# A change to a kernel

A Trainium2 kernel in Tile. Each change is traced through the code before it is run; then its result is given, and at the end why.

## The inputs

From the reference program:

~~~python
D_MODEL = 1024
BATCH = 1
SEQ = 1024
DEPTH = 2
CTX_LEN = 256
GRID_W = 64
N_MIXERS = 3
EPS = 1e-6
D_FF = 4 * D_MODEL
ATTN_HEADS = 8
ATTN_HD = D_MODEL // ATTN_HEADS // 2
ATTN_VD = 2 * ATTN_HD
QK_COLS = ATTN_HEADS * 2 * ATTN_HD
V_COLS = ATTN_HEADS * ATTN_VD
Q_BLOCK = 128
ROPE_BASE = 10000.0
S5_GROUP = 16
S5_GROUPS = D_MODEL // S5_GROUP
S5_STATE = 64
S5_CHUNK = 128
LRU_BW = 256
LRU_WIDTH = ((4 * D_MODEL // 3 + LRU_BW - 1) // LRU_BW) * LRU_BW
LRU_BLOCKS = LRU_WIDTH // LRU_BW
LRU_C = 8.0
CONV_W = 4
CONV_LEFT = 2
kernel_name = "hybrid_diffattn_s5_rglru_ctxprefix"
~~~

The reference program's inputs, by name, type and shape:

~~~text
x: float32 [1, 1024, 1024]
c: float32 [1, 1024]
ctx: float32 [1, 256, 1024]
c_ctx: float32 [1024]
ada_w: float32 [2, 1024, 6144]
ada_b: float32 [2, 6144]
norm_g: float32 [2, 4, 1024]
mlp_w1: float32 [2, 1024, 4096]
mlp_w2: float32 [2, 4096, 1024]
attn_w_qkv: float32 [1, 1024, 3072]
attn_w_o: float32 [1, 1024, 1024]
attn_lambda: float32 [1, 4, 64]
attn_subln: float32 [1, 128]
s5_a_re: float32 [1, 2, 64, 64]
s5_a_im: float32 [1, 2, 64, 64]
s5_b_re: float32 [1, 2, 64, 64, 16]
s5_b_im: float32 [1, 2, 64, 64, 16]
s5_c_re: float32 [1, 2, 64, 16, 64]
s5_c_im: float32 [1, 2, 64, 16, 64]
s5_log_dt: float32 [1, 2, 64]
s5_d: float32 [1, 1024]
s5_w_glu: float32 [1, 1024, 2048]
lru_w_in: float32 [0, 1024, 3072]
lru_conv_w: float32 [0, 4, 1536]
lru_conv_b: float32 [0, 1536]
lru_w_gate: float32 [0, 2, 2, 6, 256, 256]
lru_b_gate: float32 [0, 2, 2, 1536]
lru_a_param: float32 [0, 2, 1536]
lru_w_out: float32 [0, 1536, 1024]
~~~

## The kernel

This version passes the check below. Parts that the changes do not touch are left out, as marked.

~~~python
import numpy as np
import concourse.bass as bass
import concourse.tile as tile
from concourse import mybir
F32 = mybir.dt.float32
F32R = mybir.dt.float32r
I32 = mybir.dt.int32
AF = mybir.ActivationFunctionType
ALU = mybir.AluOpType
AX = mybir.AxisListType
KB = 256
EPS = 1e-6
# ... lines 13 to 46 left out
class Ring:
    def __init__(self, items):
        self.items, self.i = list(items), -1
    def next(self):
        self.i += 1
        return self.items[self.i % len(self.items)]
class Prog:
    def __init__(self, tc, I, out, dbg=None, stop=None):
        self.tc, self.nc, self.I, self.out = tc, tc.nc, I, out
# ... lines 56 to 58 left out
    def dma(self, out, in_):
        return self.nc.sync.dma_start(out=out, in_=in_)
# ... lines 61 to 66 left out
    def rv(self, off, *dims):
        return self.view(self.R, off, dims)
# ... lines 69 to 72 left out
    def bank(self, i, n=512):
        return self.PS[:, i * 512 : i * 512 + n]
# ... lines 75 to 81 left out
    def drain(self):
        while self.bg:
            self.step()
    def stages(self, fns, gap=None):
        at = max([self.epi_at] + [at + len(f) for at, f in self.epi]) if gap is None else self.epi_at
# ... lines 87 to 97 left out
    def mm3(self, out, ah, al, bh, bl, first, last, **kw):
        mm = self.nc.tensor.matmul
        mm(out, ah, bh, start=first, stop=False, **kw)
        mm(out, ah, bl, start=False, stop=False, **kw)
        mm(out, al, bh, start=False, stop=last, **kw)
# ... lines 103 to 115 left out
    def setup(self):
        nc, I = self.nc, self.I
# ... lines 118 to 124 left out
        rows, rows2, rows3 = self.fv(0, 128), self.fv(0.5, 128)[0:96], self.fv(1, 128)[0:64]
# ... lines 126 to 134 left out
        self.dma(rows[0:8, :], I["c"].rearrange("o (k p) -> (o k) p", p=128))
        self.dma(rows[8:16, :], I["c_ctx"].rearrange("(k p) -> k p", p=128))
        b = self.misc.next()
        nc.tensor.transpose(b[:, 0:16], rows[0:16, :], self.ident[0:16, 0:16])
# ... lines 139 to 188 left out
    def ada_half_load(self, ws, l, seg, half):
        c0 = 1024 * seg + 512 * half
        for kk, w in enumerate(ws):
            self.dma(w, self.I["ada_w"][l].rearrange("(k p) n -> p k n", p=128)[:, 2 * kk : 2 * kk + 2, c0 : c0 + 512])
# ... lines 193 to 218 left out
    def row_bc(self, dst, l, seg, m):
        self.dma(dst, self.rowd[l, seg, m].partition_broadcast(128))
# ... lines 221 to 237 left out
    G_TOK = (512, 512, 256)
# ... lines 239 to 243 left out
    def to_feature(self, tiles, A, B, hi, lo, banks, tmps, k, eng=None, act=False):
        nc = self.nc
        b = banks.next()
        n = 128 * len(tiles)
        for i, t in enumerate(tiles):
# ... lines 249 to 257 left out
    def v_norm(self, g):
        tiles = []
# ... lines 260 to 262 left out
        for x in xs:
            for sl in range(2):
                r = self.rms(x[:, sl], self.f0(4.5, 1024))
                self.nc.gpsimd.tensor_scalar(x[:, sl], x[:, sl], r, 1.0, ALU.mult, ALU.mult)
                tiles.append(x[:, sl])
        return tiles
    def phase_v(self):
        nc, I = self.nc, self.I
# ... lines 271 to 274 left out
        banks = [Ring([self.bank(i) for i in b]) for b in ((4, 6), (4, 6, 7), (4, 6, 7))]
        proj = Ring([self.bank(i) for i in range(4)])
        wr = [(self.rv(51 - 8 * i, 2, 512), self.rv(55 - 8 * i, 2, 512)) for i in range(4)]
        wt = [(hi[:, j], lo[:, j]) for hi, lo in wr for j in range(2)]
        wq = I["attn_w_qkv"][0].rearrange("(k p) n -> p k n", p=128)
        stg = Ring([self.rv(x, 2, 512) for x in (19, 23)])
# ... lines 281 to 289 left out
        def feature(g, k, eng=None):
            m = 1 if g == 2 else 0
            self.to_feature(tiles[g], A[:, m], B[:, m], self.hT[g][0], self.hT[g][1], banks[g], tmps[g], k, eng, k % 2 == 1)
        def product(b, g, i, k, ks=range(8)):
            hh, hl = (t[:, k, 128 * i : 128 * i + 128] for t in self.hT[g])
            self.mm3(b, hh, hl, wt[k][0], wt[k][1], k == ks[0], k == ks[-1])
        def out(b, nb, g, i):
            kt = (2 + 4 * g + i) if g < 2 else i
            s = stg.next()
            nc.scalar.activation(s[:, 0], b, AF.Copy)
            nc.vector.tensor_tensor(s[:, 1], b, s[:, 0].bitcast(F32), ALU.subtract)
            for h in range(2):
                self.dma(self.Vd[4 * nb : 4 * nb + 4, h, :, kt].rearrange("h p e -> p h e"),
                         s[:, h].bitcast(F32).rearrange("p (h e) -> p h e", h=4))
        tiles = [self.v_norm(0)]
        acc = self.bank(5)
        for half in range(2):
            for seg in (1, 0):
                self.ada_half(0, seg, half, self.bank(5 if seg else 7))
            kk = range(2 * half, 2 * half + 2)
            weights(load(self.raw, 0, kk), kk, [nc.vector if half else nc.gpsimd] * 2)
        self.raw = Ring([self.wv(4 * i, 1024) for i in range(3)])
        self.bg = [self.interleave([self.ada(0, seg, acc) for seg in (2, 3, 4)] + [self.rows_out(0, acc)],
                                   [self.s5_prep()])]
        bs = [proj.next() for _ in range(4)]
        for k in range(8):
            feature(0, k, nc.vector)
            for i in range(4):
                product(bs[i], 0, i, k)
        tiles.append(self.v_norm(1))
        for i in range(4):
            out(bs[i], 0, 0, i)
        for k in range(8):
            feature(1, k)
            self.step()
        tiles.append(self.v_norm(2))
        raws = load(Ring([self.f0(32.5, 1024), self.f0(36.5, 1024)]), 1, (3, 2))
        tok = [(g, i) for g in range(3) for i in range(len(self.G_TILES[g]))]
        for nb in range(2):
            for n, (g, i) in enumerate(tok[4 * (1 - nb) :]):
                if nb == 0 and n < 2:
                    for k in range(4 * n, 4 * n + 4):
                        feature(2, k)
                b = proj.next()
                ks = range(7, -1, -1) if (nb, n) in ((0, 5), (1, 0)) else range(8)
                for k in ks:
                    product(b, g, i, k, ks)
                if nb == 0 and n == 1:
                    raws += load(Ring([self.fv(0, 1024), self.fv(4, 1024)]), 1, (1, 0))
                elif nb == 0 and n == 5:
                    weights(raws, range(3, -1, -1), [None] * 4)
                out(b, nb, g, i)
                if nb and n == 1:
                    queries = self.b_start()
                if nb and n:
                    next(queries, None)
                self.step(6 if nb and n else 7)
        self.drain()
        for _ in queries:
            pass
    def proj_weights(self, h, T):
        wq = self.I["attn_w_qkv"][0].rearrange("(k p) n -> p k n", p=128)
        raw = shaped(self.raw.next(), (8, 128))
        self.dma(raw, wq[:, :, 1024 * T + 128 * h : 1024 * T + 128 * h + 128])
        wt = []
        def split(half):
            hi, lo = self.wr.next()
            self.split(hi, lo, raw[:, 4 * half : 4 * half + 4], self.nc.gpsimd)
            wt.extend((hi[:, j], lo[:, j]) for j in range(4))
            return wt
        return split
    def proj_group(self, h, T, g, wt):
        nc = self.nc
        n, c0 = self.G_TOK[g], (256, 768, 0)[g]
        b = self.qb.next()[:, 0:n]
        scale = 1.0 if T else -0.125
        t = slice(c0 - 256, c0 + 256)
        hT = self.hT[g]
        q, sw, qc, s = self.rq, self.rs, self.rc, self.stg[:, :, 0:n]
        def product(k):
# ... lines 370 to 378 stand in the diff
            out()
        def evac():
            nc.scalar.activation(q, b, AF.Copy, scale=scale)
            nc.vector.scalar_tensor_tensor(qc, b, scale, self.cosT[:, t], ALU.mult, ALU.mult)
            for j in range(4):
                self.dma(sw[32 * j : 32 * j + 32], q[32 * (j ^ 1) : 32 * (j ^ 1) + 32])
        def sine():
            nc.gpsimd.tensor_tensor(sw, sw, self.sinT[:, t], ALU.mult)
        def add():
            nc.vector.tensor_tensor(qc, qc, sw, ALU.add)
        def store():
            self.split(s[:, 0], s[:, 1], qc)
            out()
        return [product(k) for k in range(8)], [direct] if g == 2 else [evac, None, sine, add, store]
    def lam_setup(self):
        nc, I = self.nc, self.I
        t, pr = self.fv(0, 256), self.fv(1, 2, 64)
        self.dma(t, I["attn_lambda"].rearrange("o a b -> o (a b)").to_broadcast((128, 256)))
        t4 = shaped(t, (2, 2, 64))
        nc.vector.tensor_tensor(pr, t4[:, :, 0], t4[:, :, 1], ALU.mult)
        st = self.lamc = self.cst.tile([128, 12], F32, name="lamc")
        nc.vector.tensor_reduce(st[:, 0:2], pr, AX.X, ALU.add)
        nc.scalar.activation(st[:, 2:4], st[:, 0:2], AF.Exp)
        nc.scalar.activation(st[:, 4:6], st[:, 2:4], AF.Ln)
        nc.vector.tensor_tensor(st[:, 4:6], st[:, 0:2], st[:, 4:6], ALU.subtract)
        nc.vector.tensor_scalar(st[:, 4:6], st[:, 4:6], 1.0, None, ALU.add)
        nc.vector.tensor_tensor(st[:, 2:4], st[:, 2:4], st[:, 4:6], ALU.mult)
        nc.vector.tensor_tensor(st[:, 6:7], st[:, 3:4], st[:, 2:3], ALU.subtract)
        nc.vector.tensor_scalar(st[:, 6:7], st[:, 6:7], -0.2, None, ALU.add)
        self.neglam = st[:, 6:7]
        self.dma(st[:, 7:8], I["attn_subln"].rearrange("o e -> e o"))
        nc.vector.tensor_scalar(st[:, 7:8], st[:, 7:8], 0.8, None, ALU.mult)
# ... lines 411 to 436 stand in the diff
            for c in range(2):
                ts(p[c], self.PS[:, 1280 * c : 1280 * c + 1280], 1.0, None, ALU.mult, ALU.min, accum_out=sm[:, c : c + 1])
    def exps(self, u, c, p, sm, s0, sn):
        nc = self.nc
        if u == 0:
            for t in range(2):
                x = p[c][:, 256 * t : 256 * t + 256]
                nc.scalar.activation(x, x, AF.Exp, bias=sm[:, 2 * t + c : 2 * t + c + 1], scale=-1.0,
                                     accum_out=(sn if c else s0)[:, t : t + 1])
        else:
            nc.scalar.activation(p[c], p[c], AF.Exp, bias=sm[:, c : c + 1], scale=-1.0,
                                 accum_out=sn[:, 0:1] if c else s0[:, u + 1 : u + 2])
    def combine(self, u, p, s0, sn):
        v = self.nc.vector
        for t in range(2 if u == 0 else 1):
            q = t if u == 0 else u + 1
            v.reciprocal(sn[:, 2:3], sn[:, t : t + 1])
            v.scalar_tensor_tensor(sn[:, 3:4], s0[:, q : q + 1], sn[:, 2:3], self.neglam, ALU.mult, ALU.mult)
            k = slice(256 * t, 256 * t + 256) if u == 0 else slice(0, 1280)
            v.scalar_tensor_tensor(p[0][:, k], p[1][:, k], sn[:, 3:4], p[0][:, k], ALU.mult, ALU.add)
    def w_part(self, u, w, n, tb):
        if u == 0:
            for kt in range(2):
                for t in range(2):
                    self.nc.tensor.transpose(tb[:, 256 * kt + 128 * t : 256 * kt + 128 * t + 128],
                                             w[:, 256 * t + 128 * kt : 256 * t + 128 * kt + 128], self.ident)
            return shaped(tb, (2, 256)), self.wT[0][:, 0:2], self.wT[1][:, 0:2]
        k0, k1 = ((0, 4), (4, 6), (6, 10))[n]
        for kt in range(k0, k1):
            self.nc.tensor.transpose(tb[:, 128 * (kt - k0) : 128 * (kt - k0) + 128],
                                     w[:, 128 * kt : 128 * kt + 128], self.ident)
        qs = slice(128 * ((u - 1) % 2), 128 * ((u - 1) % 2) + 128)
        return shaped(tb[:, 0 : 128 * (k1 - k0)], (k1 - k0, 128)), self.wT[0][:, k0:k1, qs], self.wT[1][:, k0:k1, qs]
    def w_evac(self, tb, hi, lo, direct):
        nc = self.nc
        if direct:
            nc.scalar.activation(hi, tb, AF.Copy)
            nc.vector.tensor_tensor(lo, tb, hi.bitcast(F32), ALU.subtract)
        else:
            m, n = tb.shape[1:]
            t = shaped(self.wraw.next()[:, 0 : m * n], (m, n))
            nc.scalar.activation(t, tb, AF.Copy)
            nc.gpsimd.tensor_scalar(hi, t, 1.0, 0.0, ALU.mult, ALU.add)
            nc.gpsimd.tensor_tensor(lo, t, hi.bitcast(F32), ALU.subtract)
    def manual(self):
        nc = self.nc
        return self.tc.manual_schedule(engines={nc.tensor.engine, nc.vector.engine, nc.scalar.engine, nc.gpsimd.engine})
    AHEAD = {0: ((1, 2), (1, 0)), 2: ((1, 1),), 3: ((0, 2),), 5: ((0, 0),), 7: ((0, 1),)}
    def b_start(self):
        self.rq, self.rs, self.rc = self.fv(0, 512), self.fv(2, 512), self.fv(4, 512)
        self.cosT, self.sinT = self.wv(8, 1024), self.wv(12, 1024)
        self.raw = Ring([self.wv(0, 1024), self.wv(4, 1024)])
        self.wr = Ring([(self.rv(4 * i, 4, 128), self.rv(4 * i + 2, 4, 128)) for i in range(3)])
        self.stg = self.rv(12, 2, 512)
        self.qb = Ring([self.bank(i) for i in (4, 5)])
        splits = [self.proj_weights(0, 1), self.proj_weights(0, 0)]
        self.dma(self.cosT, self.I["cos_t"])
        self.dma(self.sinT, self.I["sin_t"])
        post = []
        for split, T in zip(splits, (1, 0)):
            split(0)
            wt = split(1)
            for g in (2, 0, 1):
                products, rest = self.proj_group(0, T, g, wt)
                for f in products:
                    f()
                for f in post:
                    f()
                rest[0]()
                post = rest[2:]
                yield
        for f in post:
            f()
    def phase_b(self):
        nc, mm = self.nc, self.nc.tensor.matmul
        p0 = Ring([self.view(self.F1, 5 * i, (1280,)) for i in range(2)])
        p1 = self.view(self.F1, 10, (1280,))
        self.wraw = Ring([self.view(self.F1, 15 + 2 * i, (512,)) for i in range(3)])
        o = self.fv(6, 256)
        sq = self.adat
# ... lines 517 to 523 stand in the diff
        def load_k(h, c):
            K = loaded[h, "k", c] = self.rv(0, 1280) if (h, c) == (7, 1) else Kr.next()
            for k0, k1 in ((0, 256), (256, 1280)):
                self.dma(K[:, k0:k1].bitcast(F32), self.Kd[h % 2, c, :, k0:k1])
        def load_v(h):
            V = loaded[h, "v"] = Vr.next(), Vr.next()
            for j in range(2):
                self.dma(V[j].bitcast(F32), self.Vd[h, j])
# ... lines 532 to 541 stand in the diff
            last = 2 if pair == 0 else 10
            for kt in range(last):
                self.mm3(pb[:, 0:256], V[0][:, kt], V[1][:, kt], self.wT[0][:, kt], self.wT[1][:, kt],
                         kt == 0, kt == last - 1)
        hst = self.fv(7, 3, 8, 10)
        def pair_out(h, pair):
            d = o7[pair % 2] if h == 7 else o
            nc.scalar.activation(d, pb[:, 0:256], AF.Copy)
            nc.gpsimd.tensor_tensor(sq, d, d, ALU.mult)
            if h < 7:
                self.dma(self.od[h, :, 256 * pair : 256 * pair + 256], d)
        def pair_sums(h, pair):
            for i in range(2):
                mm(pb[:, 256 + i : 257 + i], sq[:, 128 * i : 128 * i + 128], self.ones, start=True, stop=True)
            nc.scalar.activation(hst[:, 1, h, 2 * pair : 2 * pair + 2], pb[:, 256:258], AF.Copy)
        def norm_calc(h, q0=0, q1=10):
            tmp, v, rs = (hst[:, j, h, q0:q1] for j in range(3))
            nc.vector.tensor_tensor(tmp, tmp, tmp, ALU.mult)
            nc.vector.tensor_scalar(tmp, tmp, EPS, None, ALU.mult)
            nc.vector.scalar_tensor_tensor(v, v, 1.0 / 128, tmp, ALU.mult, ALU.add)
            return lambda: self.rsqrt(rs, v)
        nob, nrb = self.wv(4, 256), self.wv(5, 256)
        nhi, nlo = self.wv(6, 256).bitcast(F32R), self.wv(7, 256).bitcast(F32R)
        def norm_rows(h):
            nc.tensor.transpose(pb[0:10, 384:512], hst[:, 2, h], self.ident)
            rT = nrb[0:10, 0:128]
            nc.scalar.activation(rT, pb[0:10, 384:512], AF.Copy)
            self.dma(self.rsd[h], rT)
        def norm_load(h, pair):
            self.dma(nob, self.od[h, :, 256 * pair : 256 * pair + 256])
            self.dma(nrb, self.rsd[h, 2 * pair : 2 * pair + 2].rearrange("a b -> (a b)").partition_broadcast(128))
        def norm_pair(h, pair):
            nc.vector.scalar_tensor_tensor(nob, nob, self.sg, nrb, ALU.mult, ALU.mult)
            self.split(nhi, nlo, nob, nc.gpsimd)
            for j, t in enumerate((nhi, nlo)):
                self.dma(self.on[h, j, :, 256 * pair : 256 * pair + 256], t.bitcast(F32))
        cols7 = ((2, 0), (0, 0), (0, 256), (1, 0), (1, 256))
        buf6 = [(nob, nrb), (self.wv(6, 256), self.wv(7, 256))]
        pairs6 = {6: (0, 1), 7: (2, 3), 8: (4,)}
        def load6(u):
            for (ob, rb), pair in zip(buf6, pairs6[u]):
                self.dma(ob, self.od[6, :, 256 * pair : 256 * pair + 256])
                self.dma(rb, self.rsd[6, 2 * pair : 2 * pair + 2].rearrange("a b -> (a b)").partition_broadcast(128))
        def norm6(u):
            for (ob, rb), pair in zip(buf6, pairs6[u]):
                g, c0 = cols7[pair]
                nc.vector.scalar_tensor_tensor(ob, ob, self.sg, rb, ALU.mult, ALU.mult)
                self.split(self.oT[g][0][:, 6, c0 : c0 + 256], self.oT[g][1][:, 6, c0 : c0 + 256], ob, nc.gpsimd)
        o7 = [self.fv(1 + i, 256) for i in range(2)]
        diag, ones = self.fv(3, 2, 128), self.fv(0, 128)
        def norm7(pair):
            b = pb[:, 256:512]
            newton = norm_calc(7, 2 * pair, 2 * pair + 2)
            g, c0 = cols7[pair]
            def diagonals():
                newton()
                for i in range(2):
                    nc.gpsimd.tensor_scalar(diag[:, i], self.ident, hst[:, 2, 7, 2 * pair + i : 2 * pair + i + 1], 1.0,
                                            ALU.mult, ALU.mult)
            def norm():
                mm(b, ones, diag.rearrange("p a b -> p (a b)"), start=True, stop=True)
                t = o7[pair % 2]
                nc.vector.scalar_tensor_tensor(t, t, self.sg, b, ALU.mult, ALU.mult)
                self.split(self.oT[g][0][:, 7, c0 : c0 + 256], self.oT[g][1][:, 7, c0 : c0 + 256], t, nc.gpsimd)
            return diagonals, norm
        wsums, wt6 = Ring([self.wv(0, 512), self.wv(2, 512)]), []
        wregs = [(self.view(t, x, (2, 512)), self.view(t, x + 4, (2, 512))) for t, x in ((self.R1, 0), (self.R, 8), (self.R, 36))]
        wraw6 = [shaped(self.wv(x, 1024), (2, 512)) for x in (0, 8, 12)]
        def wload6(j):
            wo = self.I["attn_w_o"][0].rearrange("(k p) n -> p k n", p=128)
            self.dma(wraw6[j], wo[:, 2 * j : 2 * j + 2, 0:512])
        def wsplit6(j):
            hi, lo = wregs[j]
            self.split(hi, lo, wraw6[j], nc.gpsimd)
            wt6.extend((hi[:, i], lo[:, i]) for i in range(2))
        def beside7(u):
            if u == 0:
                self.oT = self.hgroups()
                nc.vector.memset(ones, 1.0)
            if u < 2:
# ... lines 622 to 630 stand in the diff
            b = self.bank(i - 6 if 6 < i < 8 else 7)
            def product(k):
                hh, hl = (t[:, k, c0 : c0 + 128] for t in self.oT[g])
                return lambda: self.mm3(b, hh, hl, wt6[k][0], wt6[k][1], k == 0, k == 5)
            def out():
                wsum = wsums.next()
                nc.scalar.activation(wsum, b, AF.Copy)
                self.dma(self.wod[i], wsum)
            return [product(k) for k in range(6)], [out]
        wo_order = [8, 9] + list(range(8))
        self.qb = Ring([self.bank(7)])
        load_k(0, 0)
        load_k(0, 1)
        load_q(0, 0)
        load_q(0, 1)
        load_v(0)
        units = [(h, u) for h in range(8) for u in range(9)]
        prev, todo, sums, post, tail, run7 = None, [], [], [], [], []
        split = self.proj_weights(1, 1)
        split(0)
        wts = {1: split(1)}
        def next_post():
            f = post.pop(0) if post else None
            if f:
                f()
        ready = []
        def evac():
            while ready:
                self.w_evac(*ready.pop(0))
        with self.manual():
            for n in range(72 + 5):
                h, u = units[n] if n < 72 else (8, 9)
                front = n < 72
                groups = []
                pv = todo.pop(0)[1:] if todo and todo[0][0] == n else None
                late = pv and pv[1]
                parts = 3 if prev and prev[1] else 1 if prev else 0
                if front and n - 6 >= 9 and (n - 6) % 9 < 5 and (n - 6) // 9 < 7:
                    norm_load((n - 6) // 9 - 1, (n - 6) % 9)
                if h == 7 and u > 5:
                    load6(u)
                if front:
                    K = loaded[h, 'k', 0], loaded[h, 'k', 1]
                    pair = (u + 1) // 2
                    Q = loaded[h, pair]
                    s0 = hst[:, 0, h]
                    p, sn, sm = (p0.next(), p1), self.stat.next(), self.stat.next()
                    if u == 5 and h < 7:
                        load_v(h + 1)
                        load_k(h + 1, 0)
                    if u % 2 == 0 and u < 8 and (h, pair + 1) not in loaded:
                        load_q(h, pair + 1)
                    if h < 7:
                        groups = [self.proj_group(h + 1, *a, wts[a[0]]) for a in self.AHEAD.get(u, ())]
                    if len(groups) == 2:
                        for f in groups[0][0] + groups[0][1]:
                            f()
                    self.scores(u, Q, K)
                    if u == 8 and h < 7:
                        load_k(h + 1, 1)
                        load_q(h + 1, 0)
                        load_q(h + 1, 1)
                    self.maxima(u, p, sm)
                if front:
                    if h < 7:
                        if u == 0:
                            qsplit = self.proj_weights(h + 1, 0)
                        if u == 5 and h < 6:
                            ksplit = self.proj_weights(h + 2, 1)
                if 65 <= n < 75:
                    groups = [wo_group(wo_order[n - 65])]
                fills = [[], [], []]
                if h >= 7 and groups:
                    fills = [groups[0][0][i : i + 2] for i in (0, 2, 4)]
                elif groups:
                    fills = [groups[-1][0][i:j] for i, j in (((0, 4), (4, 8), (8, 8)) if u == 3 else ((0, 3), (3, 6), (6, 8)))]
                if pv:
                    values(*pv)
                for part in range(3):
                    if part < parts:
                        tb = pb[:, 256:512] if part == 1 else self.bank(7 if part == 2 and not groups else 5)
# ... lines 712 to 798 left out
    def s5_prep(self):
        nc, I = self.nc, self.I
# ... lines 801 to 867 left out
        def to_cols(rows, T, c0, n):
            for i in range(0, n, 4):
                b = self.misc.next()
                m = min(4, n - i)
                for j in range(m):
                    nc.tensor.transpose(b[:, 128 * j : 128 * j + 128],
                                        rows[:, i + j].rearrange("p a b -> p (a b)"), self.ident)
                nc.scalar.activation(T[:, :, c0 + i : c0 + i + m], b[:, 0 : 128 * m].rearrange("p (c x) -> p x c", c=m),
# ... lines 876 to 878 left out
        def rotate():
            for c in (slice(0, 8), slice(8, 16)):
# ... lines 881 to 920 left out
        for m in (1, 2, 4):
            src = slice(1, 1 + m)
            dst = slice(1 + m, 1 + 2 * m)
# ... lines 924 to 927 left out
            tt(pr[:, dst], ta, tb, ALU.subtract)
            tt(ta, pr[:, src], fi, ALU.mult)
            tt(tb, pi[:, src], fr, ALU.mult)
            tt(pi[:, dst], ta, tb, ALU.add)
            yield
        for j, p in enumerate((pr, pi)):
# ... lines 934 to 952 left out
    def s5_tables(self, o, w, acc, acc2):
        nc, I = self.nc, self.I
        v, tt = nc.vector, nc.vector.tensor_tensor
        ins = [(y(x, 4, 34), y(x + 0.5625, 4, 32), y(x + 1.0625, 4, 32))
# ... lines 957 to 966 left out
        def load(i):
            x0 = 4 * todo[i]
            for dst, src in zip(ins[i % 3], (self.tpd, self.tcd, self.tbd)):
                self.dma(dst, src[:, x0 : x0 + 4])
        def matrices(i):
            (tp, tc_, tb_), W, XT, q = ins[i % 3], Wr[i % 2], XTr[i % 2], todo[i]
# ... lines 973 to 982 left out
        def products(i):
            tb_, W, XT, Xs, q = ins[i % 3][2], Wr[i % 2], XTr[i % 2], Xr[i % 2], todo[i]
# ... lines 985 to 995 left out
            if q % 2:
                for j in range(4):
                    dst = self.kd[x0 - 4 : x0 + 4].rearrange("(y j) c n -> j c y n", j=4)[j]
                    self.dma(dst, Ks[32 * j : 32 * j + 16])
        def lags(c):
            ys = slice(2 * c, 2 * c + 2)
# ... lines 1002 to 1056 left out
    def phase_c(self):
        nc, I = self.nc, self.I
# ... lines 1059 to 1062 left out
        wr = Ring([self.rv(4 * i, 2, 512) for i in range(12)])
        x0 = (I["x"][0], I["ctx"][0])
        A, B = self.modc[:, 0, 4], self.modc[:, 0, 3]
        yb = Ring([self.bank(i) for i in range(4)])
        tb = Ring([self.bank(5), self.bank(6)])
# ... lines 1068 to 1099 left out
        for nb in range(2):
# ... lines 1101 to 1108 left out
            for g in order:
                for i in self.G_TILES[g]:
                    y = yb.next()
                    i0 = 128 * (i - self.G_TILES[g][0])
                    hh, hl = (x[:, :, i0 : i0 + 128] for x in self.oT[g])
                    k0 = 0 if nb else 6
                    for k in range(k0, 8):
                        self.mm3(y, hh[:, k], hl[:, k], wt[k][0], wt[k][1], k == k0, k == 7)
# ... lines 1117 to 1125 left out
    PRODUCTS = (("A11", "B11", "P"), ("S1", "T1", "R"), ("S2", "T2", "P"), ("S4", "B22", "R"), ("S3", "T3", "P"),
                ("A12", "B21", "Q"), ("A22", "T4", "P"))
    def second_group(self, feature, tmps, off):
        raw = {}
        def one(k):
# ... lines 1131 to 1141 left out
        self.T = {j: (self.rv(off + 16 * j - 16, 4, 512), self.rv(off + 16 * j - 8, 4, 512)) for j in (1, 2, 3)}
        self.stages([lambda k=k, f=f: f(k) for i in range(4) for k, f in ((i, one), (i + 4, one), (i, sums))])
    def blocks(self):
        B = {}
        for g, t in enumerate(self.hT):
# ... lines 1147 to 1167 left out
    def load1(self, l, f, ring):
        w1 = self.I["mlp_w1"][l].rearrange("(k p) n -> p k n", p=128)
        raws = [ring.next() for _ in range(2)]
        for c, r in enumerate(raws):
# ... lines 1172 to 1195 left out
    def pair_products(self, w, B, mb, tmps, emit):
# ... lines 1197 to 1199 left out
        sums = {"S4": ("S2", 0, 1), "S3": ("S1", 1, 1), "A12": ("A11", 0, 0)}
        for n, x, bank in self.PRODUCTS:
            b = banks[bank]
# ... lines 1203 to 1218 left out
    def down(self, y, acc, hid, w, first, parts=1):
        nc = self.nc
        for nb in range(2):
            n = slice(512 * nb, 512 * nb + 512)
            for j, (h, lo) in enumerate(hid):
# ... lines 1224 to 1233 left out
    def mlp0_head(self):
        B = self.B = self.blocks()
        raw, ring = Ring([self.wv(8 + 2 * i, 512) for i in range(4)]), Ring([self.rv(48 + 4 * i, 2, 512) for i in range(4)])
        mb = Ring([self.bank(i) for i in (4, 7, 0, 1, 2, 3)])
        tmps = Ring([self.fv(32 + 2 * i, 512) for i in range(4)])
        for gs in ((2, 0), (1,)):
            if 1 in gs:
                self.advance()
            for f in range(self.HEAD):
                w = [self.halves(r, ring.next()) for r in self.load1(0, f, raw)]
                for g in gs:
                    n = self.G_TOK[g]
# ... lines 1246 to 1251 left out
    def mlp0_up(self):
        B, fu = self.B, lambda off, n: self.view(self.FU, off, (n,))
        raw = Ring([self.wv(2 * i, 512) for i in range(8)])
        ring = Ring([self.rv(48 + 4 * i, 2, 512) for i in range(4)] + [self.view(self.R3, 4 * i, (2, 512)) for i in range(7)])
        acc, mb = self.bank(3), Ring([self.bank(i) for i in (0, 1, 2, 4, 5, 6, 7)])
# ... lines 1257 to 1273 left out
        self.drain()
    def mlp0_start(self):
# ... lines 1276 to 1284 left out
        self.yb = Ring([self.PS[:, x : x + 1024] for x in (2048, 3072, 0)])
        self.bg = [self.s5_phases(40), self.s5_tables(40, 0, self.bank(3), self.bank(2))]
# ... lines 1287 to 1297 left out
    def load_hid(self, q, g):
        for j, (h, lo) in enumerate(self.hid_at(q, g)):
            r = self.hraw.next()[:, 0 : self.G_TOK[g]]
            self.dma(r, self.hidd[g][4 * q + j])
            self.split(h, lo, r)
    def mlp0_group(self, q, g, after):
        for n, i in enumerate(self.G_TILES[g]):
            tk = slice(128 * n, 128 * n + 128)
# ... lines 1306 to 1308 left out
    def mlp0_down(self):
# ... lines 1310 to 1314 left out
        self.drain()
# ... lines 1316 to 1332 left out
    def mlp0_rows(self, m):
        rd = lambda x: self.view(self.RD, x, (1024,)).bitcast(F32)
        rows = [self.wv(12, 1024), rd(24), rd(28)] if m else [self.wv(x, 1024) for x in (0, 4, 8)]
        for t, (l, seg) in zip(rows, ((0, 5), (1, 1), (1, 0))):
            self.row_bc(t, l, seg, m)
        self.m0rows = rows
# ... lines 1339 to 1354 left out
    def transposed(self, pr, q):
        y = self.fv(8 * pr, 2, 1024).rearrange("p s (g c) -> p g s c", c=16)[:, 16 * q : 16 * q + 16]
        c0 = 0 if pr == 4 else 32 + 32 * pr
        self.nc.vector.transpose(self.u_view()[:, 16 * q : 16 * q + 16, c0 : c0 + 32], y)
    def m0_tile(self, i):
# ... lines 1360 to 1362 left out
        y, junk = self.yacc[i], self.PS[:, 1024:2048]
# ... lines 1364 to 1366 left out
        def squares(row, eng):
            nc.scalar.activation(junk, y, AF.Square, scale=1.0 / 32, accum_out=ms)
            eng.tensor_tensor(w, y, row, ALU.mult)
# ... lines 1370 to 1384 left out
    def rms2(self, src, eps=EPS):
        nc = self.nc
        st = self.stat.next()
        for h in range(2):
            nc.scalar.activation(self.bank(3), src[:, 512 * h : 512 * h + 512], AF.Square, scale=1.0 / 32,
# ... lines 1390 to 1393 left out
    def s5(self):
        nc = self.nc
        v, act, pool, mm = nc.vector, nc.scalar, nc.gpsimd, nc.tensor.matmul
# ... lines 1397 to 1432 left out
        def xbank(n, d, j):
            b = 1024 * ((4 * n + 2 * d + j) % 3)
            return self.PS[:, b : b + 1024]
        def inputs(n, d):
            X = slots[n % 2][0] if n else shaped(x_first, (2, 4, 192))
            cols = slice(0, 160) if d == 0 else slice(32, 192)
            for j in range(2):
                b = xbank(n, d, j)
                for i in range(4):
                    o = 512 * (i // 2) + 160 * (i % 2)
                    mm(b[:, o : o + 160], X[:, d, i, 64 * j : 64 * j + 128], U[:, 4 * n + i, cols], start=True, stop=True)
        def rotate(n, d):
            (Ps, Pc), (t1, t2) = phs[(2 * n + d) % 3], ts[d][n % 2]
            for j, (t, P) in enumerate(((t1, Pc), (t2, Ps))):
# ... lines 1447 to 1457 left out
        def back(eng, n, d, j):
# ... lines 1459 to 1462 left out
            h = slice(31, 159)
            eng.tensor_tensor(o, ts[d][n % 2][1][:, :, h], (Ps if j else Pc)[:, :, h], ALU.mult)
        def outputs(n):
            X, W1, T, W2, _ = slots[n % 2]
            for i in range(4):
                o = self.bank(6 + n % 2)[:, 128 * i : 128 * i + 128]
                mm(o, U[:, 4 * n + i, 32:160], T[:, i], start=True, stop=False)
                for d in range(2):
                    for j, W in enumerate((W1, W2)):
                        mm(o, cs[d][n % 2][j][:, i], W[:, d, i], start=False, stop=d == 1 and j == 1)
# ... lines 1473 to 1479 left out
        for t, c0, w in ((A0, 0, 10), (B0, 5 * KB, 16)):
            self.dma(t, self.ptd[:, c0 : c0 + 128 * w].rearrange("p (d x w) -> p d x w", d=2, w=w)[:, :, 0:4])
# ... lines 1482 to 1485 left out
        with self.manual():
# ... lines 1487 to 1496 left out
            for n in range(19):
                run, m = n < 16, n - 2
                gelu = 0 <= m < 16
                bank, other = self.bank(6 + n % 2), self.bank(7 - n % 2)
                y = shaped(bank, (4, 8, 16))
# ... lines 1502 to 1547 left out
                for i, (a, b) in enumerate(mods):
                    if n == b:
                        self.ada_half_products(halves[i % 2 if i > 2 else 0], 1, 2 + i // 2, i % 2, self.PS[:, 1856:1984])
                if n + 1 < 16:
                    phase(n + 1, 1)
                if 3 <= n < 19:
                    tr((n - 3) // 2, 1 - n % 2, bank)
                for i, (a, b) in enumerate(mods):
# ... lines 1556 to 1561 left out
            tr_out(7, 1, bank)()
    def glu(self):
        nc, I = self.nc, self.I
        wr = Ring([self.rv(4 * i, 2, 512) for i in range(14)])
        y1 = [self.fv(4 * i, 1024) for i in range(8)]
        G = self.fv(32, 1024)
        for _ in self.rows_out(1, self.bank(3)):
# ... lines 1569 to 1572 left out
        yb = Ring([self.bank(i) for i in (0, 1, 2, 4)])
# ... lines 1574 to 1576 left out
        for g in range(2):
            for nb in range(4):
# ... lines 1579 to 1586 left out
                for t in range(4 * g, 4 * g + 4):
                    b = yb.next()
                    tk = slice(128 * (t % 4), 128 * (t % 4) + 128)
                    hh, hl = self.gT[g]
                    for k in range(8):
                        self.mm3(b, hh[:, k, tk], hl[:, k, tk], wt[k][0], wt[k][1], k == 0, k == 7)
# ... lines 1593 to 1597 left out
            if g == 0:
                self.glu_done(0, y1, G, spare, tmps, Ring([self.bank(6), self.bank(7)]))
        self.advance()
        self.glu_done(1, y1, G, [self.fv(36, 1024)] + spare[1:], tmps, Ring([self.bank(3)]))
    def glu_done(self, g, y1, G, xs, tmps, tb):
# ... lines 1603 to 1618 left out
        tiles = range(4 * g, 4 * g + 4)
        for t, x in zip(tiles, xs):
            finish(t, x)
        feature = lambda k, tmps: self.to_feature([y1[t] for t in tiles], A, B, *self.hT[g], tb, tmps, k, act=k % 2 == 1)
# ... lines 1623 to 1625 left out
        self.second_group(feature, Ring([self.fv(x, 512) for x in (40, 36, 38, 32, 34)]), 0)
    RUNS = ((0, True), (1, True), (0, False), (1, False), (0, False), (1, True), (0, False))
    def mlp1_up(self):
        nc = self.nc
        slots = [self.rv(x, 2, 512) for x in (56, 60, 64, 68, 72, 48, 52)] + [self.hv(64 + 4 * i, 2, 512) for i in range(4)]
# ... lines 1631 to 1633 left out
        mb = Ring([self.bank(i) for i in banks])
# ... lines 1635 to 1682 left out
    def mlp1_start(self):
        free = self.banks1[:4]
        self.sets = [[self.bank(i) for i in x] for x in (free, [i for i in range(8) if i not in free])]
# ... lines 1686 to 1688 left out
        self.K = None
# ... lines 1690 to 1693 left out
    def w2_block(self, dst, fp, j, h):
        f = 2 * fp + j
        self.dma(dst, self.I["mlp_w2"][1, 128 * f : 128 * f + 128, 512 * h : 512 * h + 512])
    def mlp1_load(self, s):
# ... lines 1698 to 1703 left out
        elif n == 0:
            self.w2_block(self.K[0][fp], fp, 0, 0)
            if fp > 11:
                self.w2_block(self.K[0][fp - 12], fp - 12, 0, 0)
        elif n in (2, 5):
            self.w2_block(self.K[1][fp], fp, 1, 1 if n == 2 else 0)
        self.raws[s] = a, b
    def mlp1_prep(self, s):
# ... lines 1712 to 1714 left out
        if s >= 4:
            k1, k3 = (k[fp] for k in self.K)
            if n == 1:
                tt(k1, b, k1, ALU.subtract)
            elif n in (2, 6):
                tt(k1, k3, k1, ALU.subtract)
            elif n == 4:
                tt(k3, k3, b, ALU.subtract)
            b = k3 if n in (3, 4, 5) else k1
        self.ops[s] = self.halves(a, self.slots.next()), self.halves(b, self.slots.next())
    def mlp1_down(self):
        nc = self.nc
        v, act = nc.vector, nc.scalar
        self.K = [[self.view(k, 2 * j, (512,)) for j in range(16)] for k in (self.K1, self.K3)]
        C = [self.view(self.F5, 4 * i, (1024,)) for i in range(8)]
        lo, hi = slice(0, 512), slice(512, 1024)
# ... lines 1731 to 1733 left out
        def products(s, t):
            n, fp = divmod(s, 16)
            a, w = self.ops[s]
            bank, new = self.RUNS[n]
            tk = slice(128 * t, 128 * t + 128)
            self.mm3(self.sets[bank][t], a[:, 0, tk], a[:, 1, tk], w[:, 0], w[:, 1], new and fp == 0, fp == 15,
                     skip_group_check=True)
        def evac(n, t):
            b = self.sets[self.RUNS[n][0]][t]
            dst = (C[t][:, lo], C[4 + t][:, hi], C[t][:, hi], C[t][:, hi], C[4 + t][:, hi], C[t][:, lo], None)[n]
            if n < 3:
                act.activation(dst, b, AF.Copy)
            elif n < 6:
                v.tensor_tensor(dst, dst, b, ALU.add)
# ... lines 1748 to 1768 left out
    def mlp1_done(self, t, y, b, late=None):
# ... lines 1770 to 1772 left out
        hs = slice(0, 512), slice(512, 1024)
# ... lines 1774 to 1793 left out
    def run(self):
        tc = self.tc
        pool = lambda name, **kw: tc.tile_pool(name=name, bufs=1, **kw)
        with pool("cst") as self.cst, pool("psp", space=bass.MemoryType.PSUM) as psp, \
             pool("drp", space=bass.MemoryType.DRAM) as drp, pool("hp") as hp:
            dt = lambda name, *shape: drp.tile(list(shape), F32, name=name)
            self.PS = psp.tile([128, 4096], F32, name="PS")
            self.Kd, self.Qd = dt("Kd", 2, 2, 128, 1280), dt("Qd", 2, 2, 128, 1280)
            self.Vd = dt("Vd", 8, 2, 128, 10, 128)
            self.od, self.on, self.rsd = dt("od", 7, 128, 1280), dt("on", 6, 2, 128, 1280), dt("rsd", 7, 10, 128)
# ... lines 1804 to 1808 left out
            self.hidd = [dt(f"hidd{g}", 32, 128, n) for g, n in enumerate(self.G_TOK)]
# ... lines 1810 to 1817 left out
            self.misc = Ring([self.bank(i) for i in range(6, 8)])
            with pool("r0") as rp, pool("fc") as cp:
# ... lines 1820 to 1830 left out
                for g in range(3):
                    for j in range(2):
                        self.dbg(f"oT{g}{j}", self.oT[g][j].bitcast(F32))
# ... lines 1834 to 1870 left out
            with pool("k1") as k1, pool("k3") as k3, pool("f5") as fp, pool("r5") as rp:
                self.K1, self.K3 = k1.tile([128, 32 * KB], F32, name="K1"), k3.tile([128, 32 * KB], F32, name="K3")
# ... lines 1873 to 1903 left out
~~~

## The check

Each version is built for the chip and then run in the instruction-level simulator with its race detector on. The run must end, and the outputs must be finite and agree with the reference within bounds. A version can fail by a data race, a semaphore race, a deadlock, NaN or inf, wrong values, a read of memory that it has not written, or a refusal by the build. The simulator fills memory that was never written with NaN and refuses most reads of bytes that still belong to an earlier tile. Tile gives a tile its slot at its first write; tiles of one tag take their slots in the order in which the code first writes them, while other ready work may be reordered; a deadlock over slots is found when the kernel is built.

## Change 1, to the kernel above

~~~diff
--- before.py
+++ after.py
@@ -370,9 +370,7 @@
             return lambda: self.mm3(b, wt[k][0], wt[k][1], hT[0][:, k], hT[1][:, k], k == 0, k == 7)
         def out():
             dst = self.Kd if T else self.Qd
-            for c in range(2):
-                self.dma(dst[h % 2, c, :, c0 : c0 + n].rearrange("(l r) n -> r l n", l=2),
-                         s[64 * c : 64 * c + 64].bitcast(F32))
+            self.dma(dst[h % 2, :, :, c0 : c0 + n].rearrange("l p n -> p l n"), s.bitcast(F32))
         def direct():
             nc.scalar.activation(s[:, 0], b, AF.Copy, scale=scale)
             nc.vector.scalar_tensor_tensor(s[:, 1], b, scale, s[:, 0].bitcast(F32), ALU.mult, ALU.subtract)
@@ -411,26 +409,32 @@
         self.sg = st[:, 7:8]
         self.ones = st[:, 8:9]
         nc.vector.memset(self.ones, 1.0)
+    TERMS = ((0, 0), (0, 1), (1, 0))
     def scores(self, u, Q, K):
         mm = self.nc.tensor.matmul
+        def both(qs, keys, outs):
+            for n, (i, j) in enumerate(self.TERMS):
+                for c in range(2):
+                    rows = slice(64 * c, 64 * c + 64)
+                    k0, k1 = keys[c]
+                    mm(self.PS[:, outs[c] : outs[c] + k1 - k0], Q[rows, i, qs], K[j][rows, k0:k1],
+                       start=n == 0, stop=n == 2)
         if u == 0:
             for t in range(2):
-                for c in range(2):
-                    o = self.PS[:, 512 * t + 256 * c : 512 * t + 256 * c + 256]
-                    for r in range(2):
-                        mm(o, Q[:, c, r, 128 * t : 128 * t + 128], K[c][:, 0:256], start=r == 0, stop=r == 1)
+                both(slice(128 * t, 128 * t + 128), ((0, 256), (0, 256)), (512 * t, 1024 + 512 * t))
             return
         qs = slice(128 * ((u - 1) % 2), 128 * ((u - 1) % 2) + 128)
-        for c in range(2):
-            for k0, k1 in (((0, 512), (512, 1024), (1024, 1280)), ((0, 256), (256, 768), (768, 1280)))[c]:
-                for r in range(2):
-                    mm(self.PS[:, 1280 * c + k0 : 1280 * c + k1], Q[:, c, r, qs], K[c][:, k0:k1], start=r == 0, stop=r == 1)
+        keys = (((1024, 1280), (256, 768)), ((0, 512), (768, 1280)), ((512, 1024), (0, 256)))
+        for n, k in enumerate(keys):
+            if n == 2:
+                self.nc.tensor.drain()
+            both(qs, k, (k[0][0], 1280 + k[1][0]))
     def maxima(self, u, p, sm):
         ts = self.nc.vector.tensor_scalar
         if u == 0:
             for t in range(2):
                 for c in range(2):
-                    i = 512 * t + 256 * c
+                    i = 512 * t + 1024 * c
                     ts(p[c][:, 256 * t : 256 * t + 256], self.PS[:, i : i + 256], 1.0, None, ALU.mult, ALU.min,
                        accum_out=sm[:, 2 * t + c : 2 * t + c + 1])
         else:
@@ -517,7 +521,7 @@
         self.raw = Ring([self.wv(0, 1024)])
         Kr = Ring([self.view(self.R1, 5 * i, (1280,)) for i in range(3)])
         Vr = Ring([self.rv(36 + 5 * i, 10, 128) for i in range(3)] + [self.view(self.R1, 15, (10, 128))])
-        Qr = Ring([self.rv(51 + 4 * i, 2, 2, 256) for i in range(2)])
+        Qr = Ring([self.rv(51 + 2 * i, 2, 256) for i in range(2)])
         self.wT = self.rv(16, 10, 256), self.rv(26, 10, 256)
         pb = self.bank(6)
         loaded = {}
@@ -532,10 +536,7 @@
         def load_q(h, pair):
             Q = Qr.next()
             cols = slice(256 * pair, 256 * pair + 256)
-            self.dma(Q[:, :, 0].bitcast(F32), self.Qd[h % 2, :, :, cols].rearrange("c r n -> r c n"))
-            for hl in range(2):
-                self.dma(Q[64 * hl : 64 * hl + 64, :, 1].bitcast(F32),
-                         self.Qd[h % 2, :, 64 - 64 * hl : 128 - 64 * hl, cols].rearrange("c r n -> r c n"))
+            self.dma(Q.bitcast(F32), self.Qd[h % 2, :, :, cols].rearrange("l p n -> p l n"))
             loaded[h, pair] = Q
         def values(h, pair):
             V = loaded[h, "v"]
@@ -622,9 +623,9 @@
                 wsplit6(u + 1)
             for g, k0, k1 in {0: ((2, 0, 6),), 1: ((0, 0, 3),), 2: ((0, 3, 6),), 3: ((1, 0, 3),), 4: ((1, 3, 6),)}.get(u, ()):
                 c0 = (256, 768, 0)[g]
-                for k in range(k0, k1):
-                    for j in range(2):
-                        self.dma(self.oT[g][j][:, k].bitcast(F32), self.on[k, j, :, c0 : c0 + self.G_TOK[g]])
+                for j in range(2):
+                    self.dma(self.oT[g][j][:, k0:k1].bitcast(F32),
+                             self.on[k0:k1, j, :, c0 : c0 + self.G_TOK[g]].rearrange("k p n -> p k n"))
         def wo_group(i):
             g = 2 if i > 7 else i // 4
             c0 = 128 * (i - self.G_TILES[g][0])
~~~

### Trace

1. The hunks, in order.
- `out()` in `proj_group`: two stores per call become one; `Kd`/`Qd` change meaning from [slot, map c, (l r), n] to [slot, hi/lo l, feature p, n]. Source `stg`, unchanged.
- `scores`: new `TERMS`, `both`; matmuls contract over 64 partitions (`rows` 0:64 or 64:128), three terms each; new PSUM columns for u == 0; new chunk order for u > 0; one `nc.tensor.drain()`.
- `maxima`: u == 0 read offset becomes `512 * t + 1024 * c`.
- `Qr`: two views (2, 256) at offsets 51, 53 in place of (2, 2, 256) at 51, 55.
- `load_q`: three DMAs become one.
- `beside7`: `on` to `oT` loads merged over k.

2. New DRAM layout: do writer and readers agree? `s` is `stg[:, :, 0:n]`, shape [128, 2, n], with `s[:, 0]` hi and `s[:, 1]` lo. The destination `"l p n -> p l n"` is [128, 2, n], n = 512, 512, 256 at c0 = 256, 768, 0: columns 0..1280 are all covered, both l. The unchanged `load_k(h, c)` reads `Kd[h % 2, c, :, k0:k1]`, so `K[0]` is now hi and `K[1]` lo, each with map 0 on partitions 0:64 and map 1 on 64:128 (formerly `s[64 * c : 64 * c + 64]`). `load_q` gives `Q[p, l, 256]` likewise. The partition is dim 0 on the SBUF side of both DMAs. Writer and readers agree.

3. Arithmetic. `Q[rows, i, qs]` is [64, 128], `K[j][rows, k0:k1]` is [64, ≤512]. `TERMS` give hi·hi, hi·lo, lo·hi; lo·lo is dropped, a term of second order in the split residue. Both operands start at the same partition, 0 or 64, a legal row position; the output starts at partition 0. Key coverage: c = 0 takes 1024:1280, 0:512, 512:1024; c = 1 takes 256:768, 768:1280, 0:256. Each covers 0..1280 once, at columns `k0` and `1280 + k0`, where the `maxima` read for u > 0 expects them.

4. `load_k` timing. Both `K[0]` and `K[1]` were already read by every `scores` call, and `load_k(h + 1, 1)` at u == 8 still follows `scores`. `Kr` slots: head 0 takes 0, 1; (1,0) at u = 5 takes 2; (1,1) takes 0 after head 0's last `scores`. The ring of three holds as traced.

5. PSUM banks for u > 0 (bank = column // 512).
- n = 0: c0 writes 1024:1280 (bank 2, low half); c1 writes 1536:2048 (bank 3).
- n = 1: c0 writes 0:512 (bank 0); c1 writes 2048:2560 (bank 4).
- n = 2: c0 writes 512:1024 (bank 1); c1 writes 1280:1536 (bank 2, high half).
No output crosses a bank. Within one `both` the two open groups sit in different banks, so no `start` clears the bits of an open group. The `start` of n = 2, c1 clears bank 2's bits after the n = 0, c0 group has closed; the Trainium skill, "PSUM — Partial Sum Buffer", says that only bits are cleared, not data, and that different row tiles must not access one bank at the same time, software having to keep them apart. Bank 2 is written by row tile 0 at n = 0 and by row tile 64 at n = 2. The `drain()` stands between them, and the same page says a drain waits until the engine is fully idle. `manual()` lists the tensor engine. Within one unit the pair is closed by `self.nc.tensor.drain()`.

6. Banks for u == 0. t = 0: c0 at 0:256 (bank 0), c1 at 1024:1280 (bank 2). t = 1: c0 at 512:768 (bank 1), c1 at 1536:1792 (bank 3). `maxima` reads i = 0, 1024, 512, 1536, matching. Banks 0, 1 see row tile 0 only, banks 2, 3 row tile 64 only, so no drain is needed inside this branch.

7. Across units: does bank 2 change row tile without order? Unit (h, 0) writes 1024:1280 from tile 64; unit (h, 1), n = 0, writes 1024:1280 from tile 0. Between them `maxima(0)` reads those bytes on VectorE, waiting for the first write's completion, and the second write waits for that read. From u to u + 1 (both > 0): tile 64 writes 1280:1536 last; `maxima` c = 1 reads 1280:2560, which includes bank 2; the next unit's first matmul goes to bank 2 and is a cross-engine access to that bank in `PS`, which Tile serializes behind the read. From u = 8 to u = 0: tile 0 wrote 1024:1280, `maxima` c = 0 read it, then tile 64 overwrites. Each change of tile passes through a VectorE read.

8. Neighbours on TensorE with the full 128 rows. Banks 5, 6, 7 take `proj_group` products, transposes and `values`; the 64-row matmuls never write there. `wo_group` uses `bank(i - 6 if 6 < i < 8 else 7)`: bank 1 only for i = 7, `wo_order[9]`, n = 74, after the last `scores` at n = 71 and its `maxima` read. `b_start` uses bank 4 with 128 rows; its last group is read by `evac` before unit (0, 1) writes bank 4 from tile 64. Unit (0, 0) writes banks 0..3 after `phase_v`, whose `out` reads each `proj` bank. The mixing of 64-row and 128-row matmuls in different banks is the new hazard class; on a wait at a change of tile size the Trainium skill does not say. The printed lines show every shared bank passing through a read or the drain.

9. The drain as a neighbour: it waits only on earlier work of its own engine, which waits on `load_k`, `load_q`, earlier `maxima` and other work, all issued before in program order. It adds no cycle. How the builder treats it is not printed.

10. `Qr`: with `KB = 256` elements per unit, (2, 256) is 512 elements, 2 units: 51..53 and 53..55, directly after `Vr`'s third slot at 46..51. The space shrinks. One DMA fills all 128 × 2 × 256 elements before the first read. The removed DMAs carried waits on `Qd` stores and on earlier `Q` readers; the merged DMA carries both.

11. `beside7`: `on` is [6, 2, 128, 1280]; `on[k0:k1, j, :, cols]` is [k, p, n], rearranged to [p, k, n], matching `oT[g][j][:, k0:k1]`. Ranges reach k = 5 at most. The last `norm_load` falls at n = 67 − 9 = 58 for head 5 (n − 6 = 54..58 gives (n − 6)//9 = 6, head 5); corrected, that is n = 60..64, head 5, pairs 0..4. Units (7, 0) and (7, 1) are n = 63, 64; u = 0 needs pair 0, u = 1 and 2 need pairs 1, 2, u = 4 needs pairs 3, 4 at n = 67. The bytes read per u equal those before; the `norm_pair` call is left out.

12. Weighing. Layouts, indices and accumulation groups agree, and no fault follows from the printed lines. The riskiest new access is the tile-64 write to 1280:1536 in bank 2 after the tile-0 write to 1024:1280, closed by `self.nc.tensor.drain()` at n == 2. A bank conflict between row tiles or a refusal of the drain remains the residual risk. The version should pass.

Verdict before the run: it passes the check (chance of passing: 66 in 100).

### Result

The version passed the check.

## Why change 1 passed

A near version failed with a data race:

~~~text
PsumBankConflict: PSUM bank conflict (core 0): PE WRITE(PS_66) and the earlier PE WRITE(PS_66) both use PSUM bank 2, partitions 0-31, and nothing orders them: the earlier instruction is PE instruction #1091 and engine PE is only synchronized with PE instructions through #1062. PSUM collision: two Tensor Engine matmuls from different row tiles (stationary operands at SBUF partitions 0 and 64, tiling mode 64x128) write the same PSUM bank quadrant (partitions 0-127 and 0-127) without ordering. The PE array runs different row tiles of one tiling mode concurrently; on trn2 this is NRT error 1004 (PSUM_COLLISION) at 4 or more fp32 columns per matmul and silently wrong sums at 1-2 columns.
[cut]
~~~

From that version to this one:

~~~diff
--- before.py
+++ after.py
@@ -414,12 +414,10 @@
         mm = self.nc.tensor.matmul
         def both(qs, keys, outs):
-            made = {}
             for n, (i, j) in enumerate(self.TERMS):
                 for c in range(2):
                     rows = slice(64 * c, 64 * c + 64)
                     k0, k1 = keys[c]
-                    made[c, n] = mm(self.PS[:, outs[c] : outs[c] + k1 - k0], Q[rows, i, qs], K[j][rows, k0:k1],
-                                    start=n == 0, stop=n == 2)
-            return made
+                    mm(self.PS[:, outs[c] : outs[c] + k1 - k0], Q[rows, i, qs], K[j][rows, k0:k1],
+                       start=n == 0, stop=n == 2)
         if u == 0:
             for t in range(2):
@@ -427,9 +425,9 @@
             return
         qs = slice(128 * ((u - 1) % 2), 128 * ((u - 1) % 2) + 128)
-        made = [both(qs, keys, (keys[0][0], 1280 + keys[1][0]))
-                for keys in (((1024, 1280), (256, 768)), ((0, 512), (768, 1280)), ((512, 1024), (0, 256)))]
-        self.tc.add_manual_dep(made[2][1, 0].ins, made[0][0, 2].ins.name,
-                               mybir.DependencyInfo(mybir.DependencyClass.Sync, mybir.DependencyReason.DATA),
-                               reason="one bank, two row tiles")
+        keys = (((1024, 1280), (256, 768)), ((0, 512), (768, 1280)), ((512, 1024), (0, 256)))
+        for n, k in enumerate(keys):
+            if n == 2:
+                self.nc.tensor.drain()
+            both(qs, k, (k[0][0], 1280 + k[1][0]))
     def maxima(self, u, p, sm):
         ts = self.nc.vector.tensor_scalar
~~~

The easiest place to break is PSUM bank 2 in `scores` for u > 0. The two maps now run as 64-row matmuls from partitions 0 and 64, which are two row tiles. Map 0 writes columns 1024:1280 at n = 0 and map 1 writes 1280 + (0, 256) = 1280:1536 at n = 2; both ranges lie in bank 2 (1024:1536), and no read stands between them.

The rule comes from the Trainium skill, "PSUM — Partial Sum Buffer": different row tiles may not use one bank at once, and software must separate them. The message agrees, including error 1004 at 4 or more columns. The line `self.nc.tensor.drain()` at `n == 2` separates them; the same page says a drain waits until the engine is idle.

The near version had no drain, only `add_manual_dep(made[2][1, 0].ins, made[0][0, 2].ins.name, ...)`. Its message names bank 2, stationary operands at partitions 0 and 64, an earlier write #1091, and PE synchronized only through #1062. No columns are printed, so the pair is likely these two groups. Why that edge left them unordered is not shown. Across units, the `maxima` read of bank 2 lies between the tiles in both versions. Behaviour on the chip: not run.

The trace in hindsight. Step 5 decided it: it placed both row tiles in bank 2 and closed the pair with the drain.

Step 11 is false at "n = 67 − 9 = 58 for head 5": `n - 6` = 54..58 gives n = 60..64, and the last `norm_load` is at n = 64. The step corrected this itself.

Step 7 assumed that Tile orders same-bank accesses across engines inside `manual()`. Step 9 left the builder's handling of the drain open, step 10 inferred the unit from the unprinted `view`, and step 11 lacked the `norm_pair` call. The pass settles these for the build and the simulator, as it does step 8's doubt about mixing 64-row and 128-row matmuls; on the chip, not run.

To carry over. When a change splits a 128-row matmul into 64-row matmuls from partitions 0 and 64, map every output range to its PSUM bank and find any bank written from both row tiles. Each such pair of one tiling mode whose outputs share a 32-partition quadrant of the bank needs a completion between the writes, such as a drain or another engine's read; in this case a manual dependency edge between the two matmuls did not satisfy the checker.
